# A change to a kernel

A Trainium2 kernel in raw Bass. Each change is traced through the code before it is run; then its result is given, and at the end why.

## The inputs

From the reference program:

~~~python
D_MODEL = 1024
BATCH = 1
SEQ = 512
DEPTH = 2
N_MIXERS = 2
EPS = 1e-6
SSM_EXPAND = 2
SSM_D_INNER = SSM_EXPAND * D_MODEL
SSM_HEAD_DIM = 64
SSM_HEADS = SSM_D_INNER // SSM_HEAD_DIM
SSM_GROUPS = 8
SSM_HEADS_PER_GROUP = SSM_HEADS // SSM_GROUPS
SSM_STATE = 128
SSM_CONV = 4
SSM_CHUNK = 128
SSM_BC_DIM = SSM_GROUPS * SSM_STATE
SSM_CONV_DIM = SSM_D_INNER + 2 * SSM_BC_DIM
SSM_IN_DIM = SSM_D_INNER + SSM_CONV_DIM + SSM_HEADS
ATT_HEAD_DIM = 64
ATT_Q_HEADS = D_MODEL // ATT_HEAD_DIM
ATT_KV_HEADS = 4
ATT_GQA = ATT_Q_HEADS // ATT_KV_HEADS
ATT_WIDTH = ATT_Q_HEADS * ATT_HEAD_DIM
ATT_KV_WIDTH = ATT_KV_HEADS * ATT_HEAD_DIM
ATT_IN_DIM = 2 * ATT_WIDTH + 2 * ATT_KV_WIDTH
WINDOW = 128
ATT_BLOCK = 128
ROPE_THETA = 500000.0
ROPE_DIM = ATT_HEAD_DIM // 4
N_SSM_LAYERS = (DEPTH + 1) // 2
N_ATT_LAYERS = DEPTH // 2
N_META = 16
BLOCK_Q = 128
ROPE_THETA_2 = 10000.0
RMS_EPS = 1e-6
DA_HEADS = 8
DA_HEAD_DIM = 64
DSA_HEADS = 16
DSA_HEAD_DIM = 64
IDX_HEADS = 8
def setup_inputs(seed=0):
    out = dict(first_inputs(seed))
    for name, value in second_inputs(seed + 1).items():
        if name != "x":
            out[name + "_2"] = value
    return out
def setup_inputs(seed=0):
    import zlib
    import numpy as np
    out = dict(_drawn_inputs(seed))
    spreads = {}
    factors = {'att_sinks': 5.256,
     'da_norm_2': 3.997,
     'da_lambda_q1_2': 8.0,
     'da_lambda_k1_2': 3.408,
     'da_lambda_q2_2': 2.951,
     'da_subln_2': 5.237,
     'dsa_norm_2': 6.074,
     'dsa_idx_k_norm_2': 8.0,
     'ffn_norm_2': 4.202,
     'ffn_conv_b_2': 4.296}
    for name, (base, spread) in spreads.items():
        noise = np.random.default_rng([zlib.crc32(name.encode()), seed]).standard_normal(out[name].shape)
        drawn = base * np.exp(spread * noise) if base else spread * noise
        out[name] = __import__('jax').numpy.asarray(drawn.astype(out[name].dtype))
    for name, factor in factors.items():
        out[name] = (out[name] * factor).astype(out[name].dtype)
    return out
~~~

## The kernel

This version passes the check below. Parts that the changes do not touch are left out, as marked.

~~~python
import concourse.bass as bass
from concourse import mybir
from contextlib import ExitStack
import numpy as np
F32 = mybir.dt.float32
F32R = mybir.dt.float32r
BF16 = mybir.dt.bfloat16
I32 = mybir.dt.int32
ACT = mybir.ActivationFunctionType
ALU = mybir.AluOpType
AX = mybir.AxisListType
P = 128
DM = 1024
KT = DM // P
SEQ = 512
META = 16
T2 = SEQ + META
HALF = T2 // 2
# ... lines 19 to 30 left out
TILES = [(a, min(P, T2 - a)) for a in range(0, T2, P)]
# ... lines 32 to 36 left out
def constants():
    eye = np.eye(P, dtype=np.float32)
    ones = np.ones((P, P), np.float32)
    tri = np.triu(ones)
    rot1, rot2 = np.zeros((P, P), np.float32), np.zeros((P, P), np.float32)
# ... lines 42 to 52 left out
    before = np.where(np.arange(P)[None] > np.arange(P)[:, None], 0, NEG).astype(np.float32)
# ... lines 54 to 60 left out
def wait(eng, sem, value):
    if not isinstance(value, int) or value > 0:
        eng.wait_ge(sem, value)
class Steps:
    def __init__(self, sem):
        self.sem, self.per, self.base, self.k = sem, 0, 0, 0
# ... lines 67 to 76 left out
class Stream:
    def __init__(self, iterations, units, kt, source, dmas=1):
        self.iterations, self.units, self.kt, self.source, self.dmas = iterations, units, kt, source, dmas
        self.depth = 2 if units % 2 == 0 else 3
        assert iterations == 1 or units % self.depth == 0
    def after(self, i, u, d):
        u += d
        if u >= self.units:
            i, u = i + 1, u - self.units
        return None if isinstance(i, int) and i >= self.iterations else (i, u)
class Core:
    def __init__(self, nc, a, out, ctx):
        self.nc, self.a, self.out, self.ctx = nc, a, out, ctx
        sb = self.sb
# ... lines 91 to 94 left out
        self.h, self.h_parts = self.two_names("h", [P, 2 * KT, T2])
        self.wide, self.wide_parts = self.two_names("wide", [P, FT, T2])
        self.cst = sb("cst", [P, 7 * P + 2 * T2 + 1])
        c = self.cst
        self.ident, self.ones, self.tri = c[:, 0:P], c[:, P:2 * P], c[:, 2 * P:3 * P]
        self.rot1, self.rot2 = c[:, 3 * P:4 * P], c[:, 4 * P:5 * P]
# ... lines 101 to 107 left out
        self.eps = sb("eps", [P, 1])
# ... lines 109 to 114 left out
        self.ps = ctx.enter_context(nc.psum_tensor("ps", [P, 8, 512], F32))
# ... lines 116 to 120 left out
        self.acc, self.sq, self.rstd = sb("norm_acc", [P, T2]), sb("norm_sq", [P, T2]), sb("norm_rstd", [P, T2])
# ... lines 122 to 128 left out
    def sb(self, name, shape, dt=F32, ctx=None):
        return (ctx or self.ctx).enter_context(self.nc.sbuf_tensor(name, shape, dt))
    def sem(self, name):
        return self.ctx.enter_context(self.nc.semaphore(name))
# ... lines 133 to 139 left out
    def load(self, sp, st, i, u, refill=False):
# ... lines 141 to 147 left out
        st.base = list(self.loads)
        st.first = self.split
# ... lines 150 to 161 left out
    def high(self, act, st, at):
        if at is None:
            return
        i, u = at
        act.wait_ge(self.loaded[u], st.base[u] + 16 * st.dmas * (i + 1))
        self.nc.scalar.activation(self.part(st, u, 0), self.slot(u, st.kt), ACT.Copy).then_inc(self.w_high, 1)
# ... lines 168 to 182 left out
    def product(self, st, u, out, x, start=True, stop=True, before=None, tiles=None):
# ... lines 184 to 196 left out
        self.k, self.kt, self.x, self.high, self.low = k, kt, x, high, low
# ... lines 198 to 202 left out
        k.nc.scalar.activation(self.high(f), self.x(f), ACT.Copy).then_inc(k.nsem["high"], 1)
    def dve(self, dve, f):
        k = self.k
        dve.wait_ge(k.nsem["high"], self.base["high"] + f + 1)
# ... lines 207 to 211 left out
def cols(w, r0, kt, c, n=P):
    return w[r0:r0 + kt * P, bass.ds(c, n)].rearrange("(k p) n -> p k n", p=P)
def both(ap):
    return ap.rearrange("p (a n) -> p a n", a=2)
# ... lines 216 to 218 left out
    nc, a, ps = k.nc, k.a, k.ps
    with ExitStack() as ctx:
        def sb(n, s, d=F32):
            return k.sb(n, s, d, ctx)
# ... lines 223 to 308 left out
                def do(ins):
                    steps.mark(ins)
                    steps.settle(dve)
# ... lines 312 to 356 left out
class Norm:
    def __init__(self, k, src, kt, T, gain, dst, post=None, parts=None):
        self.spread = Spread(k, kt, dst, *parts) if parts else None
        self.k, self.src, self.kt, self.T, self.gain, self.dst, self.post = k, src, kt, T, gain, dst, post
# ... lines 361 to 374 left out
        m.then_inc(k.nsem["summed"], 1)
# ... lines 376 to 394 left out
        nc.scalar.activation(self.view(k.sq, T), total, ACT.Ln, scale=1.0 / (self.kt * P), bias=k.eps[:]).then_inc(n["rstd_steps"], 1)
# ... lines 396 to 411 left out
    def high(self, act):
        if self.spread:
            for f in range(self.kt):
                act.wait_ge(self.k.nsem["normalised"], self.base["normalised"] + f + 1)
                self.spread.act(act, f)
# ... lines 417 to 435 left out
class StepSizes:
# ... lines 437 to 439 left out
        self.raw, self.e, self.u, self.r, self.big = (
            k.sb("dt_" + x, [P, CHUNKS, SSM_HEADS], F32, ctx) for x in ("raw", "e", "u", "r", "big"))
# ... lines 442 to 462 left out
    def act_decays(self, act):
# ... lines 464 to 466 left out
        nc.scalar.activation(dts[:, 4, :, :], self.k.ps[:, 4, 0:self.n].rearrange("p (c h) -> p c h", c=CHUNKS), ACT.Exp).then_inc(self.s_act, 1)
    def dve(self, dve):
        k, n, dts, steps = self.k, self.n, self.dts, self.steps
        raw, e, u, r, big = self.raw, self.e, self.u, self.r, self.big
        def do(ins):
            steps.mark(ins)
            steps.settle(dve)
# ... lines 474 to 497 left out
def ssm(k, st, nxt, pre):
    nc, ps = k.nc, k.ps
    v = nc.vector
    with ExitStack() as ctx:
        def sb(n, s, d=F32):
            return k.sb("ssm_" + n, s, d, ctx)
# ... lines 504 to 509 left out
        sem = {x: k.sem("ssm_" + x) for x in (
            "lin_done", "lin_free", "conv", "silu", "group", "tr", "cb", "bc", "xt", "xd", "cbm", "seg", "m",
            "bt", "ebc", "dec", "cs", "y", "state", "gate")}
# ... lines 513 to 515 left out
        sqg = sb("squares", [P, SEQ])
# ... lines 517 to 520 left out
        TR, CB, BC, Y, S = ps[:, 2, :], ps[:, 3, :], ps[:, 4, :], (ps[:, 5, :], ps[:, 6, :]), ps[:, 7, :]
        def scal(q, c, r=None):
            return gs[:, q * CHUNKS + c, :] if r is None else gs[:, q * CHUNKS + c, r:r + 1]
        with nc.Block() as block:
# ... lines 525 to 528 left out
            def _(pe):
                def piece(i, p):
                    k.split_ready(pe, st, i, p)
                    wait(pe, sem["lin_free"], 6 * i + p - 1)
                    first = isinstance(i, int) and i == p == 0
                    k.product(st, p, ps[:, p % 2, :], k.hx(0, SEQ), before=(lambda f: pre.ready(pe, f)) if first else None).then_inc(sem["lin_done"], 1)
# ... lines 535 to 589 left out
            def _(act):
                def evict(i, p):
                    act.wait_ge(sem["lin_done"], 6 * i + p + 1)
                    k.high(act, st, st.after(i, p, st.depth))
                    if p < 4:
                        wait(act, sem["conv"], 4 * i - 3 + p if not isinstance(i, int) or i else 0)
                        nc.scalar.activation(u[:, p, 3:3 + SEQ], ps[:, p % 2, :], ACT.Copy).then_inc(sem["lin_free"], 1)
                    else:
                        wait(act, sem["gate"], 2 * i)
                        nc.scalar.activation(zs[:, p - 4, :], ps[:, p % 2, :], ACT.Silu).then_inc(sem["lin_free"], 1)
                def chunk(s, c):
# ... lines 601 to 603 left out
                    nc.scalar.activation(bt[:], TR[:, 2 * P:3 * P], ACT.Copy).then_inc(sem["bt"], 1)
                    act.wait_ge(sem["seg"], n + 1)
                    nc.scalar.activation(seg[:], seg[:], ACT.Exp).then_inc(sem["dec"], 1)
                    if c:
                        wait(act, sem["cs"], 3 * s + c - 1)
                        nc.scalar.activation(ebc[:].rearrange("p r l -> p (r l)"), BC, ACT.Exp).then_inc(sem["ebc"], 1)
# ... lines 610 to 633 left out
            def _(pool):
# ... lines 635 to 639 left out
                def squares(s):
                    for j in range(2):
# ... lines 642 to 644 left out
                        nc.gpsimd.tensor_tensor(k.acc[:, 0:SEQ], k.acc[:, 0:SEQ], sqg[:], ALU.add).then_inc(n["accumulated"], 1)
# ... lines 646 to 657 left out
                nc.gpsimd.memset(k.acc[:], 0.0).then_inc(n["accumulated"], 1)
# ... lines 659 to 666 left out
            def _(dve):
                def do(ins):
                    steps.mark(ins)
                    steps.settle(dve)
                def conv(s, q):
                    tile = (2 * s, 2 * s + 1, 16 + s, 24 + s)[q]
                    dve.wait_ge(sem["lin_free"], 6 * s + q + 1)
                    wait(dve, sem["silu"], 4 * s)
                    acc = cw[:, q, :]
                    def do(ins):
                        conv_steps.mark(ins)
                        conv_steps.settle(dve)
# ... lines 679 to 704 left out
                def carry(s, c):
# ... lines 706 to 708 left out
                    if c:
# ... lines 710 to 712 left out
                        v.tensor_tensor(hs[:], ht[:], S[:, 0:2 * P], ALU.add).then_inc(sem["state"], 1)
# ... lines 714 to 717 left out
                def gate(s):
                    dve.wait_ge(sem["y"], 4 * s + 4)
                    dve.wait_ge(sem["lin_free"], 6 * s + 6)
                    for j in range(2):
# ... lines 722 to 724 left out
                        v.tensor_copy(k.wide[:, bass.ds(2 * s + j, 1), 0:SEQ].rearrange("p a t -> p (a t)"), yg[:, j, :]).then_inc(sem["gate"], 1)
# ... lines 726 to 753 left out
def project(k, name, st, nxt, ksplit, x, parts, T, store, stored, pre=None):
    nc, ps = k.nc, k.ps
# ... lines 756 to 758 left out
    s_done, s_free = k.sem(name + "_done"), k.sem(name + "_free")
# ... lines 760 to 765 left out
    with nc.Block() as block:
# ... lines 767 to 773 left out
        def _(pe):
            def step(i):
                for u in range(st.units):
                    tile, part = divmod(u, ksplit)
                    k.split_ready(pe, st, i, u)
                    for b, (c, w) in enumerate(hs):
                        q = tile * len(hs) + b
                        if part == 0:
                            wait(pe, s_free, per * i + q - 1)
# ... lines 783 to 786 left out
                        if part == ksplit - 1:
                            m.then_inc(s_done, 1)
# ... lines 789 to 796 left out
        def _(act):
            def step(i):
                for u in range(st.units):
                    tile, part = divmod(u, ksplit)
                    if part == ksplit - 1:
                        act.wait_ge(s_free, per * i + (tile + 1) * len(hs))
# ... lines 803 to 805 left out
                    if part == ksplit - 1:
                        nc.scalar.activation(k.sq[:, 0:T], stored(tiles * i + tile), ACT.Square).then_inc(n["squared"], 1)
# ... lines 808 to 819 left out
        def _(dve):
# ... lines 821 to 825 left out
            nc.vector.memset(k.acc[:], 0.0).then_inc(n["accumulated"], 1)
            dve.wait_ge(n["accumulated"], b_acc + 1)
            with dve.Fori(0, st.iterations) as i:
                for t in range(tiles):
                    for b, (c, w) in enumerate(hs):
                        q = t * len(hs) + b
                        dve.wait_ge(s_done, per * i + q + 1)
                        store(tiles * i + t, c, w, ps[:, q % (2 * ksplit), 0:w]).then_inc(s_free, 1)
                    dve.wait_ge(n["squared"], tiles * i + b_sq + t + 1)
                    nc.vector.tensor_tensor(k.acc[:, 0:T], k.acc[:, 0:T], k.sq[:, 0:T], ALU.add).then_inc(n["accumulated"], 1)
                    dve.wait_ge(n["accumulated"], tiles * i + b_acc + t + 2)
def swa(k, st, nxt, pre):
    nc, ps = k.nc, k.ps
    v = nc.vector
    with ExitStack() as ctx:
        def sb(n, s, d=F32):
            return k.sb("swa_" + n, s, d, ctx)
        raw, rop = sb("raw", [P, 3, SEQ]), sb("roped", [P, 3, SEQ])
        vT, vt, gate = sb("vT", [P, SEQ]), sb("v", [P, 4, 64]), k.wide[:, 8:16, 0:SEQ]
        t1, t2 = sb("t1", [P, SEQ]), sb("t2", [P, SEQ])
# ... lines 846 to 848 left out
        sem = {x: k.sem("swa_" + x) for x in (
            "lin_done", "lin_free", "rot", "rope", "vtr", "v", "s", "nm", "exp", "es", "pn", "t", "pt", "pv", "out")}
        steps = Steps(k.sem("swa_steps"))
        S = ps[:, 2:4, :].rearrange("p b (x j) -> p (b x) j", x=2)
        PT = ps[:, 4:6, :].rearrange("p b (x j) -> p (b x) j", x=2)
        O = (ps[:, 6, :], ps[:, 7, :])
        order = (0, 2, 3)
        HEAD = (0, 2, 1, 3)
        with nc.Block() as block:
# ... lines 858 to 864 left out
            def _(pe):
                def piece(i, q):
                    k.split_ready(pe, st, i, q)
                    wait(pe, sem["lin_free"], 6 * i + q - 1)
                    first = isinstance(i, int) and i == q == 0
                    k.product(st, q, ps[:, q % 2, :], k.hx(0, SEQ), before=(lambda f: pre.ready(pe, f)) if first else None).then_inc(sem["lin_done"], 1)
                def rot(s, q):
                    pe.wait_ge(sem["lin_free"], 6 * s + order[q] + 1)
                    if q == 0:
                        wait(pe, sem["pt"], 4 * s)
                    if q == 2:
                        pe.wait_ge(sem["rope"], 3 * s + 1)
                    nc.tensor.matmul(ps[:, 4 + q % 2, :], k.rot1, raw[:, q, :], start=True, stop=True).then_inc(sem["rot"], 1)
                def vtr(s):
                    pe.wait_ge(sem["lin_free"], 6 * s + 2)
# ... lines 880 to 883 left out
                def scores(s, n):
                    if n == 0:
                        pe.wait_ge(sem["v"], s + 1)
                        pe.wait_ge(sem["rope"], 3 * s + 3)
                    else:
                        pe.wait_ge(sem["exp"], 16 * s + 4 * n)
                    k0 = 0 if n else P
                    for x, r in enumerate(HEAD):
                        h = slice(64 * (r % 2), 64 * (r % 2) + 64)
                        nc.tensor.matmul(S[:, x, k0:2 * P], k.identb[:], k.maskb[:, k0:2 * P], start=True, stop=False)
                        m = nc.tensor.matmul(S[:, x, k0:2 * P], rop[h, 1 + r // 2, n * P:(n + 1) * P],
                                             rop[h, 0, (n - 1) * P + k0:(n + 1) * P], start=False, stop=True)
                    m.then_inc(sem["s"], 1)
# ... lines 897 to 939 left out
            def _(act):
                def evict(i, q):
                    act.wait_ge(sem["lin_done"], 6 * i + q + 1)
                    k.high(act, st, st.after(i, q, st.depth))
                    src = ps[:, q % 2, :]
                    if q in order:
                        wait(act, sem["rope"], 3 * i - 2 + order.index(q) if not isinstance(i, int) or i else 0)
                        nc.scalar.activation(raw[:, order.index(q), :], src, ACT.Copy).then_inc(sem["lin_free"], 1)
                    elif q == 1:
                        wait(act, sem["vtr"], i)
                        nc.scalar.activation(vT[:], src, ACT.Copy).then_inc(sem["lin_free"], 1)
                    else:
                        nc.scalar.activation(gate[:, bass.ds(2 * i + q - 4, 1), :].rearrange("p a t -> p (a t)"), src, ACT.Silu).then_inc(sem["lin_free"], 1)
                def vtok(s):
                    act.wait_ge(sem["vtr"], s + 1)
                    wait(act, sem["pv"], 4 * s)
                    nc.scalar.activation(vt[:], ps[:, 2, :].rearrange("p (t d) -> p t d", t=4)[:, :, 0:64], ACT.Copy).then_inc(sem["v"], 1)
                def exps(s, n):
# ... lines 958 to 963 left out
                    nc.scalar.activation(es[:], es[:], ACT.Exp).then_inc(sem["es"], 1)
                def store_pt(s, n):
# ... lines 966 to 968 left out
                    nc.scalar.activation(pt[:, :, b0:2, :], PT.rearrange("p r (b q) -> p r b q", b=2)[:, :, b0:2, :],
                                         ACT.Copy).then_inc(sem["pt"], 1)
# ... lines 971 to 993 left out
            def _(dve):
                def do(ins):
                    steps.mark(ins)
                    steps.settle(dve)
                def step(s):
# ... lines 999 to 1001 left out
                    for q in range(3):
                        dve.wait_ge(sem["lin_free"], 6 * s + order[q] + 1)
                        do(v.tensor_tensor(t1[:], raw[:, q, :], k.cos1[:], ALU.mult))
                        dve.wait_ge(sem["rot"], 3 * s + q + 1)
                        do(v.tensor_tensor(t2[:], ps[:, 4 + q % 2, :], k.sin1[:], ALU.mult))
                        v.tensor_tensor(rop[:, q, :], t1[:], t2[:], ALU.add).then_inc(sem["rope"], 1)
                        dve.wait_ge(sem["rope"], 3 * s + q + 1)
# ... lines 1009 to 1022 left out
                    dve.wait_ge(sem["lin_free"], 6 * s + 6)
# ... lines 1024 to 1031 left out
def pairs(k, name, st, nxt, diff, pre=None, mb=None, vall=None):
    nc, ps = k.nc, k.ps
# ... lines 1034 to 1042 left out
    with ExitStack() as ctx:
        def sb(n, s, d=F32):
            return k.sb(f"{name}_{n}", s, d, ctx)
        raw, rop, t1, t2 = k.wide[:, 8:10, :], k.wide[:, 10:12, :], k.wide[:, 12:14, :], k.wide[:, 14, :]
# ... lines 1047 to 1051 left out
        osq, lnv, rstd = (k.wide[:, j, :] for j in range(19, 22)) if diff else (None,) * 3
        def head(s):
            return k.wide[:, bass.ds(s, 1), :].rearrange("p a t -> p (a t)")
        sem = {x: k.sem(f"{name}_{x}") for x in (
            "lin_done", "lin_free", "cos", "rot", "rope", "v", "s", "nm", "exp", "pn", "t", "pt", "pv", "o") + (
            ("vtr", "osq", "oss", "rstd", "out") if diff else ())}
        steps = Steps(k.sem(name + "_steps"))
        S = ps[:, 2:6, :].rearrange("p (c x) j -> p c (x j)", c=2)
# ... lines 1060 to 1063 left out
        with nc.Block() as block:
# ... lines 1065 to 1071 left out
            def _(pe):
                def piece(i, q, tiles):
                    u, b = divmod(q, 2)
                    if tiles[0] == 0:
                        k.split_ready(pe, st, i, u)
                        wait(pe, sem["lin_free"], NP * i + q - 1)
                    first = pre and isinstance(i, int) and i == q == 0
                    m = k.product(st, u, ps[:, b, 0:HALF], k.hx(b * HALF, HALF), before=(lambda f: pre.ready(pe, f)) if first else None, tiles=tiles)
                    if tiles[-1] == KT - 1:
                        m.then_inc(sem["lin_done"], 1)
                def rot(s, q):
                    if q == 0:
                        pe.wait_ge(sem["lin_free"], NP * s + NP)
# ... lines 1085 to 1089 left out
                    m.then_inc(sem["rot"], 1)
# ... lines 1091 to 1096 left out
                def scores(s, n):
                    c, nq = TILES[n]
                    N = c + nq
                    if n == 0:
                        pe.wait_ge(sem["rope"], 2 * s + 2)
                    elif n < 4:
                        pe.wait_ge(sem["exp"], 10 * s + 2 * n)
                    for x in range(2):
                        h = slice(64 * x, 64 * x + 64)
                        for lo, hi in (((0, c), (c, N)) if diff else ((0, min(N, 512)), (512, N))):
                            if lo >= hi:
                                continue
                            masked = not diff or lo == c
                            m = nc.tensor.matmul(S[0:nq, x, lo:hi], rop[h, 0, c:N], rop[h, 1, lo:hi], start=True, stop=not masked)
                            if masked:
                                mask = k.maskb[0:nq, P:P + nq] if diff else mb[0:nq, n, lo:hi]
                                m = nc.tensor.matmul(S[0:nq, x, lo:hi], k.identb[0:nq, 0:nq], mask, start=False, stop=True)
                    m.then_inc(sem["s"], 1)
                def trans(s, n):
                    _, nq = TILES[n]
                    if n == 0:
                        pe.wait_ge(sem["v"], s + 1)
                        if diff:
                            wait(pe, sem["rstd"], 3 * s - 2)
# ... lines 1121 to 1143 left out
                def squares(s):
# ... lines 1145 to 1195 left out
            def _(act):
                def evict(i, q):
                    u, b = divmod(q, 2)
                    act.wait_ge(sem["lin_done"], NP * i + q + 1)
                    if u < 2:
                        wait(act, sem["rot"], 2 * i - 1 + u if not isinstance(i, int) or i else 0)
                        wait(act, sem["cos"], 2 * i - 1 + u if not isinstance(i, int) or i else 0)
                        dst = raw[:, u, b * HALF:(b + 1) * HALF]
                    else:
                        wait(act, sem["vtr"], i)
                        dst = vT[:, b * HALF:(b + 1) * HALF]
                    nc.scalar.activation(dst, ps[:, b, 0:HALF], ACT.Copy).then_inc(sem["lin_free"], 1)
                def vtok(s):
                    if not diff:
                        wait(act, sem["pv"], 5 * s)
                        nc.scalar.activation(vt[:, 0:4, :], vall[:, bass.ds(s, 1), 0:4, :].rearrange("p a t d -> p (a t) d"), ACT.Copy)
                        nc.scalar.activation(vt[0:META, 4, :], vall[0:META, bass.ds(s, 1), 4, :].rearrange("p a d -> p (a d)"),
                                             ACT.Copy).then_inc(sem["v"], 1)
# ... lines 1214 to 1217 left out
                    nc.scalar.activation(vt[0:META, 4, :], ps[0:META, 7, 0:P], ACT.Copy).then_inc(sem["v"], 1)
# ... lines 1219 to 1225 left out
                def store_pt(s, n):
# ... lines 1227 to 1232 left out
                    nc.scalar.activation(pt[:, :, 0:w], TP[:, 0:maps, 0:w], ACT.Copy).then_inc(sem["pt"], 1)
                def store_o(s, n):
                    c, nq = TILES[n]
                    act.wait_ge(sem["pv"], 5 * s + n + 1)
                    nc.scalar.activation(head(s)[:, c:c + nq], O[:, 0:nq], ACT.Copy).then_inc(sem["o"], 1)
# ... lines 1238 to 1243 left out
                def take_sum(s):
                    act.wait_ge(sem["oss"], s + 1)
                    nc.scalar.activation(both(lnv), ps[:, 6:8, 0:HALF], ACT.Copy).then_inc(sem["rstd"], 1)
                def rms(s):
                    act.wait_ge(sem["rstd"], 3 * s + 1)
                    nc.scalar.activation(lnv, lnv, ACT.Ln, scale=1.0 / P, bias=k.eps[:]).then_inc(sem["rstd"], 1)
                    act.wait_ge(sem["rstd"], 3 * s + 2)
                    wait(act, sem["out"], s)
                    nc.scalar.activation(rstd, lnv, ACT.Exp, scale=-0.5).then_inc(sem["rstd"], 1)
                def squares(s):
                    act.wait_ge(sem["o"], 5 * s + 5)
                    nc.scalar.activation(osq, head(s), ACT.Square).then_inc(sem["osq"], 1)
# ... lines 1256 to 1290 left out
                if diff:
                    squares(NI - 1), take_sum(NI - 1), rms(NI - 1)
            @block.vector
            def _(dve):
                def do(ins):
                    steps.mark(ins)
                    steps.settle(dve)
                def head_norm(s):
                    dve.wait_ge(sem["rstd"], 3 * s + 3)
                    v.scalar_tensor_tensor(head(s), head(s), k.sub8[:], rstd,
                                           ALU.mult, ALU.mult).then_inc(sem["out"], 1)
                def step(s, tail=True):
                    steps.begin(s)
                    for q in range(2):
                        dve.wait_ge(sem["lin_free"], NP * s + 2 * q + 2)
                        v.tensor_tensor(t1[:, q, :], raw[:, q, :], k.cos2, ALU.mult).then_inc(sem["cos"], 1)
                    dve.wait_ge(sem["cos"], 2 * s + 2)
                    for q in range(2):
                        dve.wait_ge(sem["rot"], 2 * s + q + 1)
                        do(v.tensor_tensor(both(t2), ps[:, 4 - 2 * q:6 - 2 * q, 0:HALF], both(k.sin2), ALU.mult))
                        v.tensor_tensor(rop[:, q, :], t1[:, q, :], t2, ALU.add).then_inc(sem["rope"], 1)
                        dve.wait_ge(sem["rope"], 2 * s + q + 1)
                    for n, (c, nq) in enumerate(TILES):
                        N = c + nq
                        dve.wait_ge(sem["s"], 5 * s + n + 1)
                        if diff:
                            do(v.reduce_max(mx[0:nq, :], S[0:nq, :, 0:N], AX.X))
                        else:
                            for x in range(2):
                                do(v.reduce_max(mx[0:nq, x:x + 1], S[0:nq, x, 0:N], AX.X))
# ... lines 1321 to 1324 left out
                        if diff:
                            do(v.tensor_scalar(rd[0:nq, 1:2], rd[0:nq, 1:2], k.neglam[0:nq, :], None, ALU.mult))
                            do(v.tensor_scalar(pn[0:nq, 0, 0:N], p[0:nq, 1, 0:N], rd[0:nq, 1:2], None, ALU.mult))
                            v.scalar_tensor_tensor(pn[0:nq, 0, 0:N], p[0:nq, 0, 0:N], rd[0:nq, 0:1], pn[0:nq, 0, 0:N],
                                                   ALU.mult, ALU.add).then_inc(sem["pn"], 1)
                        else:
                            do(v.tensor_scalar(pn[0:nq, 0, 0:N], p[0:nq, 0, 0:N], rd[0:nq, 0:1], None, ALU.mult))
                            v.tensor_scalar(pn[0:nq, 1, 0:N], p[0:nq, 1, 0:N], rd[0:nq, 1:2], None, ALU.mult).then_inc(sem["pn"], 1)
                    if diff and tail:
                        head_norm(s - 1)
                    steps.end()
                if pre:
                    pre.dve(dve)
                step(0, tail=False)
                with dve.Fori(1, NI) as s:
                    step(s)
                if diff:
                    head_norm(NI - 1)
def index(k, st, vst, nxt, pre, mb, vall):
    nc, ps, a = k.nc, k.ps, k.a
    v = nc.vector
    NH = 8
# ... lines 1347 to 1367 stand in the diff
            def _(pool):
                for u in range(st.units):
                    k.low(pool, st, (0, u))
                k.low_all(pool, vst)
# ... lines 1372 to 1400 stand in the diff
                    for b in range(2):
                        wait(pe, s_vfree, 2 * j + b - 1)
                        k.product(vst, j % 4, ps[:, 4 + b, 0:HALF], k.hx(b * HALF, HALF)).then_inc(s_vdone, 1)
                def values_transposed(j):
                    pe.wait_ge(s_vfree, 2 * j + 2)
                    wait(pe, s_vout, j)
# ... lines 1407 to 1413 stand in the diff
                        q = NH * n + x
                        h = slice(64 * (x % 2), 64 * (x % 2) + 64)
                        wait(pe, s_rel, q - 1)
                        for lo, hi in ((0, min(N, 512)), (512, N)):
# ... lines 1418 to 1423 stand in the diff
                            values_transposed(j - 1)
                values_transposed(7)
            @block.scalar
            def _(act):
                k.high_first(act, st)
                pre.act(act)
# ... lines 1430 to 1459 stand in the diff
                            wait(act, s_vtr, j - 1)
                            nc.scalar.activation(vT[:, j % 2, b * HALF:(b + 1) * HALF], ps[:, 4 + b, 0:HALF], ACT.Copy).then_inc(s_vfree, 1)
                        if j + 2 < 8:
                            k.high(act, vst, divmod(j + 2, 4))
                        if j:
                            store_values(j - 1)
                store_values(7)
            @block.vector
            def _(dve):
                def do(ins):
# ... lines 1470 to 1478 stand in the diff
                        v.scalar_tensor_tensor(raw[:, 4, :], raw[:, 4, :], k.col(V_IDX), rstd, ALU.mult, ALU.mult).then_inc(s_kn, 1)
                        dve.wait_ge(s_kn, 1)
                    else:
                        dve.wait_ge(s_free, 2 * order.index(u) + 2)
                    do(v.tensor_tensor(t1, raw[:, u, :], k.cos2, ALU.mult))
                    dve.wait_ge(s_rot, j + 1)
# ... lines 1485 to 1490 stand in the diff
                    for x in range(NH):
                        q = NH * n + x
# ... lines 1493 to 1501 stand in the diff
                        continue
                    do(v.memset(sc[0:nq, 0:META], 1e30))
                    do(v.scalar_tensor_tensor(sc[0:nq, c:N], k.maskf[0:nq, P:P + nq], 1e8, sc[0:nq, c:N], ALU.mult, ALU.add))
                    for _ in range(TOPK // 8):
                        do(v.max(m8[0:nq, :], sc[0:nq, 0:N]))
                        do(v.match_replace(sc[0:nq, 0:N], m8[0:nq, :], sc[0:nq, 0:N], -3e38))
                    do(v.tensor_scalar(mb[0:nq, n, 0:N], sc[0:nq, 0:N], -2e38, NEG, ALU.is_gt, ALU.mult))
                steps.end()
def ffn_up(k, name, l, st, nxt, pre):
    nc, ps = k.nc, k.ps
    v = nc.vector
    w0, w2 = (2 + 2 * l) * P, (3 + 2 * l) * P
    with ExitStack() as ctx:
        u = k.sb(name + "_u", [P, 4, 2 + T2], F32, ctx)
        cc = k.sb(name + "_c", [P, 4, T2], F32, ctx)
        s_done, s_free, s_conv, s_silu, s_out = (k.sem(f"{name}_{x}") for x in ("done", "free", "conv", "silu", "out"))
        steps = Steps(k.sem(name + "_steps"))
        with nc.Block() as block:
            @block.sync
            def _(sp):
                k.stream(sp, st, nxt)
# ... lines 1523 to 1526 left out
            def _(pe):
                def step(i):
                    for x in range(4):
                        k.split_ready(pe, st, i, x)
                        for b in range(2):
                            wait(pe, s_free, 8 * i + 2 * x + b - 1)
                            first = isinstance(i, int) and x == b == 0
                            k.product(st, x, ps[:, b, 0:HALF], k.hx(b * HALF, HALF), before=(lambda f: pre.ready(pe, f)) if first else None).then_inc(s_done, 1)
# ... lines 1535 to 1539 left out
            def _(act):
                def step(i):
                    for y in range(2):
                        for x in (2 * y, 2 * y + 1):
                            for b in range(2):
                                act.wait_ge(s_done, 8 * i + 2 * x + b + 1)
                                wait(act, s_conv, 4 * i - 3 + x if not isinstance(i, int) or i else 0)
                                nc.scalar.activation(u[:, x, 2 + b * HALF:2 + (b + 1) * HALF], ps[:, b, 0:HALF], ACT.Copy).then_inc(s_free, 1)
                            k.high(act, st, st.after(i, x, st.depth))
# ... lines 1549 to 1557 left out
            def _(dve):
                def do(ins):
                    steps.mark(ins)
                    steps.settle(dve)
                def step(i):
                    steps.begin(i)
                    for y in range(2):
                        for x in (2 * y, 2 * y + 1):
                            tile = 2 * i + y + FT * (x % 2)
                            dve.wait_ge(s_free, 8 * i + 2 * x + 2)
                            acc = cc[:, x, :]
                            do(v.tensor_scalar(acc, u[:, x, 0:T2], k.col(w0 + tile), k.col(w2 + 2 * FT + tile), ALU.mult, ALU.add))
                            do(v.scalar_tensor_tensor(acc, u[:, x, 1:1 + T2], k.col(w0 + 2 * FT + tile), acc, ALU.mult, ALU.add))
                            v.scalar_tensor_tensor(acc, u[:, x, 2:2 + T2], k.col(w2 + tile), acc, ALU.mult, ALU.add).then_inc(s_conv, 1)
                            dve.wait_ge(s_conv, 4 * i + x + 1)
                        dve.wait_ge(s_silu, 2 * i + y + 1)
                        v.tensor_tensor(k.wide[:, bass.ds(2 * i + y, 1), :].rearrange("p a t -> p (a t)"), cc[:, 2 * y, :], cc[:, 2 * y + 1, :],
# ... lines 1575 to 1584 left out
def finish(k, pre):
    nc, ps = k.nc, k.ps
    with ExitStack() as ctx:
        o = k.sb("out_tok", [P, 4, DM], F32, ctx)
        s_t, s_c, s_out = k.sem("fin_transposed"), k.sem("fin_copied"), k.sem("out_stored")
        with nc.Block() as block:
            @block.tensor
            def _(pe):
                pre.pe(pe)
                for t in range(4):
                    for g in range(2):
                        for f in range(4):
                            if t == 0:
                                pre.ready(pe, 4 * g + f)
                            m = nc.tensor.transpose(ps[:, 2 * t + g, f * P:(f + 1) * P],
                                                    k.h[:, KT + 4 * g + f, META + t * P:META + (t + 1) * P], k.ident)
                    m.then_inc(s_t, 1)
            @block.scalar
            def _(act):
                pre.act(act)
                for t in range(4):
                    act.wait_ge(s_t, t + 1)
                    nc.scalar.activation(o[:, t, :].rearrange("p (b n) -> p b n", b=2), ps[:, 2 * t:2 * t + 2, :], ACT.Copy).then_inc(s_c, 1)
# ... lines 1608 to 1611 left out
            def _(sp):
                for t in range(4):
                    sp.wait_ge(s_c, t + 1)
                    sp.dma_start(k.out[0, t * P:(t + 1) * P, :], o[:, t, :]).then_inc(s_out, 16)
                sp.wait_ge(s_out, 64)
def build(nc, a, out, probe=None, dump=None):
    with ExitStack() as ctx:
        k = Core(nc, a, out, ctx)
        v = nc.vector
        w_in, w_att, w_da, w_dsa = a["ssm_w_in"][0], a["att_w_in"][0], a["da_w_qkv_2"][0], a["dsa_w_in_2"][0]
        def one(w, kt, col, row=lambda i, u: 0):
            return lambda i, u: [(0, P, w, row(i, u), col(i, u))]
        def twice(w, c):
            return [(0, 64, w, 0, c), (64, 64, w, 0, c)]
        def split(w, kt, n=1):
            return Stream(2 * n, 4, kt, lambda i, u: [(0, P, w, (u % n) * kt * P, i * (4 // n * P) + (u // n) * P)])
        def ssm_col(g, u):
            return (2048 + 256 * g, 2176 + 256 * g, 4096 + P * g, 5120 + P * g, 256 * g, 128 + 256 * g)[u]
        def swa_unit(j, u):
            two = (u == 0, u == 1)
            if two[0] or two[1]:
                return twice(w_att, 1024 + 256 * u + 64 * j)
            c = (256 * j, 128 + 256 * j, 1536 + 256 * j, 1664 + 256 * j)[u - 2]
            return [(0, 64, w_att, 0, c), (64, 64, w_att, 0, c + 64)]
# ... lines 1636 to 1641 stand in the diff
            return Stream(FT // 2, 4, KT, one(w, KT, lambda i, u: i * (2 * P) + (u // 2) * P + (u % 2) * FF))
        S = {
            "ssm": Stream(GROUPS, 6, KT, one(w_in, KT, ssm_col)),
            "ssm_out": split(a["ssm_w_out"][0], KT, 2),
            "swa": Stream(KV, 6, KT, swa_unit, dmas=2),
            "swa_out": split(a["att_w_out"][0], KT),
# ... lines 1648 to 1654 stand in the diff
            "up1": up(1), "down1": split(a["ffn_w_down_2"][1], FK, 2),
        }
        names = list(S)
        for n in names:
            k.start_stream(S[n])
        following = {n: (S[names[j + 1]] if j + 1 < len(names) else None) for j, n in enumerate(names)}
        if probe:
            order = ["ssm", "swa", "da", "ffn0", "dsa", "ffn1"]
            ends = {"ssm": "ssm_out", "swa": "swa_out", "da": "da_out", "ffn0": "down0", "dsa": "dsa_out", "ffn1": "down1"}
            following[ends[probe]] = None
        def done(x):
            if probe != x:
                return False
            s = k.sem("dumped")
            with nc.Block() as block:
                @block.sync
                def _(sp):
                    sp.dma_start(dump, k.res[:]).then_inc(s, 16)
                    sp.wait_ge(s, 16)
# ... lines 1674 to 1680 left out
        def wide1(f):
            return k.wide[:, f, 0:SEQ]
# ... lines 1683 to 1686 left out
        def wide2(f):
            return k.wide[:, f, :]
# ... lines 1689 to 1694 left out
        def to_res(t, c, n, src):
            dst = k.res[:, bass.ds(t, 1), c:c + n].rearrange("p a t -> p (a t)")
            return v.tensor_tensor(dst, src, dst, ALU.add)
        setup(k, S["ssm"])
        parts1 = lambda f: k.h_parts[:, f, 0:SEQ], lambda f: k.h_parts[:, KT + f, 0:SEQ]
        parts2 = lambda f: k.h_parts[:, f, :], lambda f: k.h_parts[:, KT + f, :]
# ... lines 1701 to 1706 left out
        buffers = k.wide[:, 20:22, 0:SEQ], k.wide[:, 16:20, 0:SEQ]
        swa(k, S["swa"], following["swa"], Norm(k, r1, KT, SEQ, V_PRE + 8, h1, post=(y1, V_POST, r1, *buffers), parts=parts1))
        project(k, "swa_out", S["swa_out"], following["swa_out"], 1, wide1, (parts1[1], wide_low1), SEQ, to_y, y_tile)
        buffers = k.wide[:, 4:6, 0:SEQ], k.wide[:, 0:4, :]
# ... lines 1711 to 1750 left out
~~~

## The check

Each version is built for the chip and then run in the instruction-level simulator with its race detector on. The run must end, and the outputs must be finite and agree with the reference within bounds. A version can fail by a data race, a semaphore race, a deadlock, NaN or inf, wrong values, a read of memory that it has not written, or a refusal by the build. The simulator fills memory that was never written with NaN and refuses most reads of bytes that still belong to an earlier tile.

## Change 1, to the kernel above

~~~diff
--- before.py
+++ after.py
@@ -1347,21 +1347,20 @@
     with ExitStack() as ctx:
         def sb(n, s, d=F32):
             return k.sb("idx_" + n, s, d, ctx)
-        raw, rop, t1, t2 = k.wide[:, 0:5, :], k.wide[:, 5:10, :], k.wide[:, 10, :], k.wide[:, 11, :]
-        wwi, wi = sb("wwi", [P, KT, NH]), sb("wi", [P, 5, NH])
+        rop, raw, t1, t2 = k.wide[:, 0:5, :], k.wide[:, 5:10, :], k.wide[:, 10, :], k.wide[:, 11, :]
+        wiT, wi = k.wide[:, 16, :], sb("wi", [P, 5, NH])
         kn, lnv, rstd = (k.wide[:, j, :] for j in (12, 13, 14))
-        rel, sc, m8 = k.wide[:, 15:17, :], k.wide[:, 17, :], sb("m8", [P, 8])
-        s_wi, s_done, s_free, s_wip, s_sq, s_ss, s_r, s_kn, s_rot, s_rope, s_s, s_rel, s_acc, s_ones = (k.sem("idx_" + x) for x in (
-            "wi_loaded", "lin_done", "lin_free", "wi_product", "squares", "summed", "rstd", "kn", "rot", "rope", "scores", "relu", "acc", "m"))
+        rel, sc, m8 = k.wide[:, 5:5 + NH, :], k.wide[:, 15, :], sb("m8", [P, 8])
+        s_done, s_free, s_wip, s_sq, s_ss, s_r, s_kn, s_rot, s_rope, s_s, s_rel, s_acc, s_ones = (k.sem("idx_" + x) for x in (
+            "lin_done", "lin_free", "wi_product", "squares", "summed", "rstd", "kn", "rot", "rope", "scores", "relu", "acc", "m"))
         s_vdone, s_vfree, s_vtr, s_vout = (k.sem("values_" + x) for x in ("lin_done", "lin_free", "transposed", "stored"))
         vT = k.wide[:, 18:20, :]
         values_after = [[0], [1, 2], [3, 4], [5, 6], [7]]
         steps = Steps(k.sem("idx_steps"))
-        order = [4, 0, 1, 2, 3]
+        order = [4, 0, 1, 2, 3, 5]
         with nc.Block() as block:
             @block.sync
             def _(sp):
-                sp.dma_start(wwi[:], cols(a["dsa_w_in_2"][0], 0, KT, 3648, NH)).then_inc(s_wi, 16)
                 k.stream(sp, st, vst)
                 k.stream(sp, vst, nxt)
             @block.gpsimd
@@ -1372,29 +1371,32 @@
             @block.tensor
             def _(pe):
                 pre.pe(pe)
-                for j, u in enumerate(order):
+                def rotate(j):
+                    if j == 4:
+                        pe.wait_ge(s_kn, 1)
+                    else:
+                        pe.wait_ge(s_free, 2 * order.index(j) + 2)
+                    wait(pe, s_rope, j)
+                    for b in range(2):
+                        m = nc.tensor.matmul(ps[:, 2 + b, 0:HALF], k.rot2, raw[:, j, b * HALF:(b + 1) * HALF], start=True, stop=True)
+                    m.then_inc(s_rot, 1)
+                for j in range(st.units):
                     k.split_ready(pe, st, 0, j)
                     for b in range(2):
                         wait(pe, s_free, 2 * j + b - 1)
                         k.product(st, j, ps[:, b, 0:HALF], k.hx(b * HALF, HALF), before=(lambda f: pre.ready(pe, f)) if j == b == 0 else None).then_inc(s_done, 1)
-                pe.wait_ge(s_wi, 16)
+                    if j == 1:
+                        pe.wait_ge(s_sq, 1)
+                        for b in range(2):
+                            m = nc.tensor.matmul(ps[:, 4 + b, 0:HALF], k.ones, kn[:, b * HALF:(b + 1) * HALF], start=True, stop=True)
+                        m.then_inc(s_ss, 1)
+                    if j >= 2:
+                        rotate(j - 2)
+                rotate(4)
+                pe.wait_ge(s_free, 2 * st.units)
                 for t, (c, n) in enumerate(TILES):
-                    for f in range(2 * KT):
-                        m = nc.tensor.matmul(ps[0:n, 6, t * NH:(t + 1) * NH], k.h_parts[:, f, c:c + n].bitcast(F32), wwi[:, f % KT, :], start=f == 0, stop=f == 2 * KT - 1)
+                    m = nc.tensor.transpose(ps[0:n, 6 + t // 4, (t % 4) * P:(t % 4 + 1) * P], wiT[:, c:c + n], k.ident)
                 m.then_inc(s_wip, 1)
-                pe.wait_ge(s_sq, 1)
-                for b in range(2):
-                    m = nc.tensor.matmul(ps[:, 4 + b, 0:HALF], k.ones, kn[:, b * HALF:(b + 1) * HALF], start=True, stop=True)
-                m.then_inc(s_ss, 1)
-                for j, u in enumerate([0, 1, 2, 3, 4]):
-                    if u == 4:
-                        pe.wait_ge(s_kn, 1)
-                    else:
-                        pe.wait_ge(s_free, 2 * order.index(u) + 2)
-                    wait(pe, s_rope, j)
-                    for b in range(2):
-                        m = nc.tensor.matmul(ps[:, 2 + b, 0:HALF], k.rot2, raw[:, u, b * HALF:(b + 1) * HALF], start=True, stop=True)
-                    m.then_inc(s_rot, 1)
                 pe.wait_ge(s_rope, 5)
                 def values(j):
                     k.split_ready(pe, vst, *divmod(j, 4))
@@ -1407,7 +1409,7 @@
                     for t, (c, n) in enumerate(TILES):
                         m = nc.tensor.transpose(ps[0:n, 6 + t // 4, (t % 4) * P:(t % 4 + 1) * P], vT[:, j % 2, c:c + n], k.ident)
                     m.then_inc(s_vtr, 1)
-                for n in range(5):
+                def scores(n):
                     c, nq = TILES[n]
                     N = c + nq
                     for x in range(NH):
@@ -1418,6 +1420,12 @@
                             if lo < hi:
                                 m = nc.tensor.matmul(ps[0:nq, 2 * (q % 2) + lo // 512, 0:hi - lo], rop[h, x // 2, c:N], rop[h, 4, lo:hi], start=True, stop=True)
                         m.then_inc(s_s, 1)
+                scores(0)
+                for n in range(5):
+                    if n < 4:
+                        scores(n + 1)
+                    if n == 0:
+                        pe.wait_ge(s_acc, 1)
                     for j in values_after[n]:
                         values(j)
                         if j:
@@ -1430,30 +1438,36 @@
                 for j, u in enumerate(order):
                     for b in range(2):
                         act.wait_ge(s_done, 2 * j + b + 1)
-                        nc.scalar.activation(raw[:, u, b * HALF:(b + 1) * HALF], ps[:, b, 0:HALF], ACT.Copy).then_inc(s_free, 1)
-                    if j + st.depth < st.units:
-                        k.high(act, st, (0, j + st.depth))
+                        dst = wiT if u == 5 else raw[:, u, :]
+                        nc.scalar.activation(dst[:, b * HALF:(b + 1) * HALF], ps[:, b, 0:HALF], ACT.Copy).then_inc(s_free, 1)
+                    if j + 2 < st.units:
+                        k.high(act, st, (0, j + 2))
                     else:
-                        if j >= 3:
-                            k.high(act, vst, (0, j - 3))
-                nc.scalar.activation(kn, raw[:, 4, :], ACT.Square).then_inc(s_sq, 1)
-                act.wait_ge(s_ss, 1)
-                nc.scalar.activation(both(lnv), ps[:, 4:6, 0:HALF], ACT.Ln, scale=1.0 / P, bias=k.eps[:]).then_inc(s_r, 1)
-                act.wait_ge(s_r, 1)
-                nc.scalar.activation(rstd, lnv, ACT.Exp, scale=-0.5).then_inc(s_r, 1)
+                        k.high(act, vst, (0, j + 2 - st.units))
+                    if j == 0:
+                        nc.scalar.activation(kn, raw[:, 4, :], ACT.Square).then_inc(s_sq, 1)
+                    if j == 1:
+                        act.wait_ge(s_ss, 1)
+                        nc.scalar.activation(both(lnv), ps[:, 4:6, 0:HALF], ACT.Ln, scale=1.0 / P, bias=k.eps[:]).then_inc(s_r, 1)
+                        act.wait_ge(s_r, 1)
+                        nc.scalar.activation(rstd, lnv, ACT.Exp, scale=-0.5).then_inc(s_r, 1)
                 def store_values(j):
                     act.wait_ge(s_vtr, j + 1)
                     nc.scalar.activation(vall[:, j, 0:4, :].rearrange("p t d -> p (t d)"), ps[:, 6, :], ACT.Copy)
                     nc.scalar.activation(vall[0:META, j, 4, :], ps[0:META, 7, 0:P], ACT.Copy).then_inc(s_vout, 1)
-                for n in range(5):
+                def relus(n):
                     c, nq = TILES[n]
                     N = c + nq
                     for x in range(NH):
                         q = NH * n + x
                         act.wait_ge(s_s, q + 1)
-                        wait(act, s_acc, q - 1)
+                        wait(act, s_acc, q - NH + 1)
                         flat = ps[0:nq, 2 * (q % 2):2 * (q % 2) + 2, :].rearrange("p b j -> p (b j)")
-                        nc.scalar.activation(rel[0:nq, q % 2, 0:N], flat[:, 0:N], ACT.Relu, scale=0.125).then_inc(s_rel, 1)
+                        nc.scalar.activation(rel[0:nq, x, 0:N], flat[:, 0:N], ACT.Relu, scale=0.125).then_inc(s_rel, 1)
+                relus(0)
+                for n in range(5):
+                    if n < 4:
+                        relus(n + 1)
                     for j in values_after[n]:
                         for b in range(2):
                             act.wait_ge(s_vdone, 2 * j + b + 1)
@@ -1470,9 +1484,6 @@
                     steps.mark(ins)
                     steps.settle(dve)
                 pre.dve(dve)
-                dve.wait_ge(s_wip, 1)
-                for t, (c, n) in enumerate(TILES):
-                    do(v.tensor_scalar(wi[0:n, t, :], ps[0:n, 6, t * NH:(t + 1) * NH], float(NH ** -0.5), None, ALU.mult))
                 for j, u in enumerate([0, 1, 2, 3, 4]):
                     if u == 4:
                         dve.wait_ge(s_r, 2)
@@ -1485,6 +1496,9 @@
                     do(v.tensor_tensor(both(t2), ps[:, 2:4, 0:HALF], both(k.sin2), ALU.mult))
                     v.tensor_tensor(rop[:, u, :], t1, t2, ALU.add).then_inc(s_rope, 1)
                     dve.wait_ge(s_rope, j + 1)
+                dve.wait_ge(s_wip, 1)
+                for t, (c, n) in enumerate(TILES):
+                    do(v.tensor_scalar(wi[0:n, t, :], ps[0:n, 6 + t // 4, (t % 4) * P:(t % 4) * P + NH], float(NH ** -0.5), None, ALU.mult))
                 for n in range(5):
                     c, nq = TILES[n]
                     N = c + nq
@@ -1493,9 +1507,9 @@
                         dve.wait_ge(s_rel, q + 1)
                         w = wi[0:nq, n, x:x + 1]
                         if x == 0:
-                            v.tensor_scalar(sc[0:nq, 0:N], rel[0:nq, q % 2, 0:N], w, None, ALU.mult).then_inc(s_acc, 1)
+                            v.tensor_scalar(sc[0:nq, 0:N], rel[0:nq, x, 0:N], w, None, ALU.mult).then_inc(s_acc, 1)
                         else:
-                            v.scalar_tensor_tensor(sc[0:nq, 0:N], rel[0:nq, q % 2, 0:N], w, sc[0:nq, 0:N], ALU.mult, ALU.add).then_inc(s_acc, 1)
+                            v.scalar_tensor_tensor(sc[0:nq, 0:N], rel[0:nq, x, 0:N], w, sc[0:nq, 0:N], ALU.mult, ALU.add).then_inc(s_acc, 1)
                         dve.wait_ge(s_acc, q + 1)
                     if n == 0:
                         do(v.tensor_copy(mb[:, 0, 0:P], k.maskb[:, P:2 * P]))
@@ -1636,6 +1650,8 @@
         def idx_unit(i, u):
             if u == 0:
                 return twice(w_dsa, 3584)
+            if u == 5:
+                return [(0, 8, w_dsa, 0, 3648), (8, 120, w_dsa, 0, 3528)]
             return [(0, 64, w_dsa, 0, 3072 + P * (u - 1)), (64, 64, w_dsa, 0, 3136 + P * (u - 1))]
         def up(l):
             w = a["ffn_w_up_2"][l]
@@ -1648,7 +1664,7 @@
             "da": Stream(8, 3, KT, one(w_da, KT, lambda i, u: i * P + u * DM)),
             "da_out": split(a["da_w_o_2"][0], KT),
             "up0": up(0), "down0": split(a["ffn_w_down_2"][0], FK, 2),
-            "idx": Stream(1, 5, KT, idx_unit, dmas=2),
+            "idx": Stream(1, 6, KT, idx_unit, dmas=2),
             "values": Stream(2, 4, KT, one(w_dsa, KT, lambda i, u: 4 * i * P + u * P + 2 * DM)),
             "dsa": Stream(8, 2, KT, one(w_dsa, KT, lambda i, u: i * P + u * DM)),
             "dsa_out": split(a["dsa_w_o_2"][0], KT),
~~~

### Trace

1. The hunks in order.
- Buffers: `rop` moves to `wide` 0:5, `raw` to 5:10, `rel` to 5:13 (eight tiles), `sc` to 15, and `wiT` is tile 16. `wwi` and `s_wi` go away. `order` gains a sixth entry, 5.
- Sync: the `wwi` DMA is removed.
- PE: a `rotate(j)` helper is interleaved with the products. The `ones` matmul into banks 4 and 5 moves to j == 1. The weight product becomes transposes of `wiT` into banks 6 and 7, and `scores` runs one block ahead.
- ACT: evictions pick `dst`, the `high` lookahead becomes 2, the Square moves to j == 0, and Ln/Exp move to j == 1. `relus` runs one block ahead with a new `s_acc` wait.
- DVE: the `wi` scaling moves after the rope and reads the transposes. `rel` is indexed by x.
- Build: `idx_unit` gets u == 5, and the stream gets 6 units.

2. Does the stream change fit? Six units give depth 2 where five gave 3. ACT j = 0..3 raises `st` units 2..5, and j = 4, 5 raises `vst` units 0 and 1. Each follows `act.wait_ge(s_done, 2 * j + b + 1)` at b = 1, so unit j's product has read its part before it is replaced. The "ssm" and "swa" streams already have 6 units, so `loaded[5]` exists. Unit 5 takes columns 3648..3655 into 0..7 and 3528..3647 into 8..127, which is 128 columns in two DMAs and matches `dmas=2`. The bodies of `high_first`, `split_ready` and `low` are left out.

3. Do the new `wide` overlaps hurt? `rel` covers `raw` (5..9), `t1` (10), `t2` (11) and `kn` (12). ACT's first Relu waits `s_s` 1, which PE raises after `pe.wait_ge(s_rope, 5)`. That count comes after all DVE reads of `raw`, `t1` and `t2`. PE's reads of `raw` and `kn` come earlier in its queue; matmuls complete in program order, as the Trainium skill's TensorE page says. The overlaps are ordered. The set 0..16, 18, 19 lies within what the old code used.

4. PE and DVE progress in the projection. rotate(0) is issued at j = 2 and waits `s_free` 4, which two evictions give. rotate(1) at j = 3 waits `s_free` 6 and `s_rope` 1; DVE's first rope needs `s_free` 4 and `s_rot` 1. rotate(3) at j = 5 waits 10, already required by product 5's b = 1 wait. rotate(4) waits `s_kn`, which needs `s_r` 2, raised at ACT j = 1. ACT j = 1 waits `s_ss`, which PE raises after product 1 and `s_sq` 1, and ACT raises that at j = 0. No cycle appears.

5. What orders the moved Square? At j = 0, u is 4 and `dst` is `raw[:, 4, :]`. ACT's sequence is:
- wait `s_done` 1, Copy half 0, `s_free` becomes 1;
- wait `s_done` 2, Copy half 1, `s_free` becomes 2;
- `k.high(act, st, (0, 2))`;
- `nc.scalar.activation(kn, raw[:, 4, :], ACT.Square).then_inc(s_sq, 1)`.

The Square reads both halves that ACT itself has just written, and no `act.wait_ge(s_free, 2)` stands between.

6. Could some wait in between carry that order indirectly? PE's waits before products 0 and 1 of j = 0 are `wait(pe, s_free, 2 * j + b - 1)`, with values -1 and 0, and `wait` skips both. So `s_done` 2 implies no `s_free` count at all. `high` is printed whole: it waits `self.loaded[u]`, a DMA count for unit 2's weights, then issues a Copy from the slot into a part and increments `w_high`. Nothing there waits on an ACT write of `raw`. In the removed version the Square came after the eviction at j = 4, whose `s_done` 10 followed PE's wait for `s_free` 8. The write of `raw[:, 4]` (`s_free` 2) was then complete by a semaphore chain. The move cuts that chain.

7. Is queue order enough on ACT? The ScalarE queue is strict FIFO, but that is issue order. The Trainium skill's VectorE page says the pipeline drain does not make a same-engine read after write safe and that a semaphore is needed, and it extends the stale read to a ScalarE accumulator output used as the next operand. The kernel's other ACT chains wait on ACT's own increments: `act.wait_ge(s_r, 1)` between Ln and Exp, and `act.wait_ge(sem["o"], 5 * s + 5)` before the Square in `pairs`. One unrelated Copy from `high` lies between here. That may hide stale data in time, since the same page measured that one intervening DVE op removed staleness on DVE, but it is not an ordering the race detector can follow. The read of `raw[:, 4, :]` is unordered with both writes, the later half most closely.

8. The remaining ACT chain at j == 1: Ln reads banks 4 and 5 after `s_ss` 1, Exp waits `s_r` 1, and DVE waits `s_r` 2. This part is ordered.

9. Weight transposes: PE waits `s_free` 12, so `wiT` is complete. `wiT[:, c:c + n]` transposes to `ps[0:n, 6 + t // 4, ...]`; t = 4 lands in bank 7 with n = 16. DVE reads columns 0..7 after `s_wip`. Values later reuse banks 6 and 7, but only after `pe.wait_ge(s_acc, 1)`, which follows DVE's settled `wi` steps. Banks 0 and 1 for q = 0 are free by `s_free` 12, and banks 2 and 3 by `s_rope` 5.

10. Scores pipeline: for q = 8, `rel` tile 0 was read by accumulation 0, and `wait(act, s_acc, q - NH + 1)` asks 1. For q = 39 it asks 32, covering accumulation 31. PE reuses a bank pair after `s_rel` q - 1, which covers Relu q - 2. PE in scores(2) needs `s_rel` up to 22, which ACT raises in `relus(2)` after values 0. No deadlock appears.

11. Weighing: values, space, banks and waits hold on the printed lines. The one unordered pair is ACT's Copy into `raw[:, 4, :]` and its Square at j == 0, present on every schedule because the program has no wait there. The forecast is a data race reported by the detector. The remaining doubt is whether the detector takes ACT's own queue, with a Copy in between, as ordered.

Verdict before the run: it fails with a data race (chance of passing: 14 in 100).

### Result

The version failed with a data race.

~~~text
RaceCondition: Single-core race (core 0)
READ(wide) without proper synchronization with prior op WRITE(wide) which is Activation instruction #1052, but this READ is only synchronized with Activation instructions through #1051.
Prior Instruction I-10543 : ACT Activation wait:S[idx_lin_done]>=1 out=[dt.float32@wide_set+4752:[[11616, 128], [1, 264]]] in=[dt.float32@ps_set:[[4096, 128], [1, 264]], 0, 1, 0] func=ActivationFunctionType.Copy  update:S[idx_lin_free]++1
Current Instruction I-10548 : ACT Activation out=[dt.float32@wide_set+6336:[[11616, 128], [1, 528]]] in=[dt.float32@wide_set+4752:[[11616, 128], [1, 528]], 0, 1, 0] func=ActivationFunctionType.Square  update:S[idx_squares]++1
~~~

## Trying a fix

Steps 5 to 7 found it: offset 4752 is tile 9, `raw[:, 4, :]`; #1052 is its first-half Copy, while I-10548, the Square, is synchronized only through #1051. A repair needs `s_free` 2, covering both Copies, directly before the moved Square.

~~~diff
--- before.py
+++ after.py
@@ -1446,4 +1446,5 @@
                         k.high(act, vst, (0, j + 2 - st.units))
                     if j == 0:
+                        act.wait_ge(s_free, 2)
                         nc.scalar.activation(kn, raw[:, 4, :], ACT.Square).then_inc(s_sq, 1)
                     if j == 1:
~~~

The two evictions at j == 0 bring `s_free` to exactly 2 without needing the Square, so the wait ends and orders both writes before the read. Every later `s_free` increment follows this wait in ACT's queue, so no count races. The remaining risk is a second fault hidden by the first, in the scores pipeline or in the left-out slot and part bodies; the printed lines show none, so passing is likely. Chance of passing: 88 in 100.

The patched version passed the check.

The run confirms that `s_free` 2 before the Square closes the race and that the rest of the change passes the check; the patched version was not run on a chip. The patch cures the fault: it orders both Copies before the read that needs them. It keeps the whole change and gives up only the Square's freedom to start before the Copies complete.

## Why change 1 failed

The rule that decides the case: on ScalarE or VectorE, a same-engine read after write needs a wait or an explicit drain that covers the write; it comes from the message and from the Trainium skill's VectorE page.

Before the change the Square followed the evictions at `j = 4`, whose wait on the products implied PE's earlier wait for `s_free` 8, past the 2 needed.

Harm on a chip is unclear: `high`'s Copy stands between, and the page measured one intervening op as enough only for DVE.

The trace in hindsight. The forecast was right, and for the real cause. Step 5 decided it by listing the two Copies and the Square with no wait between; step 6 closed the indirect path with -1 and 0, which recount correctly. The values 1 and 32 for `s_acc`, 22 for `s_rel` and 12 for `s_free` also recount correctly.

Step 2 leaned on unseen `high_first`, `split_ready` and `low`. Step 6 took `high` as printed whole though left-out lines follow it. Step 11's doubt about ACT's own queue is settled: the detector does not take it as order. The patched version's pass shows that this check meets no second fault behind the first.

To carry over. When an instruction is moved up closer to writes of its own engine that it reads, check whether a wait that covers those writes, direct or through another engine, still precedes it; count the value, since early trips can skip the wait.
